# A change to a kernel

A Trainium2 kernel in raw Bass. Each change is traced through the code before it is run; then its result is given, and at the end why.

## The inputs

From the reference program:

~~~python
D_MODEL = 1024
BATCH = 1
SEQ = 1024
DEPTH = 1
DEC_BATCH = 8
DEC_SEQ = 1
PAST_LEN = 256
PAGE_SIZE = 128
N_HEADS = 8
HEAD_DIM = 64
V_DIM = 2 * HEAD_DIM
QK_WIDTH = N_HEADS * 2 * HEAD_DIM
ATTN_WIDTH = N_HEADS * V_DIM
ROPE_THETA = 10000.0
Q_BLOCK = 128
POOL_WINDOWS = (2, 4, 8, 16)
POOL_GROUPS = len(POOL_WINDOWS)
POOL_GROUP_DIM = 128
POOL_WIDTH = POOL_GROUPS * POOL_GROUP_DIM
POOL_OUT_DIM = D_MODEL // POOL_GROUPS
POOL_BUF = max(POOL_WINDOWS) - 1
N_BRANCHES = 2
IN_COLS = 2 * QK_WIDTH + ATTN_WIDTH + POOL_WIDTH + N_BRANCHES * D_MODEL
N_GROUPS = 4
EXPERTS_PER_GROUP = 4
N_EXPERTS = N_GROUPS * EXPERTS_PER_GROUP
TOP_K_IN_GROUP = 2
EXPERT_FF = D_MODEL // 4
LN_EPS = 1e-5
SUBLN_EPS = 1e-5
N_MOD = 6
kernel_name = "hybrid_pool_diffattn_hmoe_decode_step"
~~~

The reference program's inputs, by name, type and shape:

~~~text
x_prompt: float32 [1, 1024, 1024]
x_sample: float32 [8, 1, 1024]
cache_k: float32 [1, 20, 128, 8, 2, 64]
cache_v: float32 [1, 20, 128, 8, 128]
state_pool: float32 [1, 8, 15, 512]
page_table: int32 [8, 2]
c_prompt: float32 [1, 1024]
c_sample: float32 [8, 1024]
w_ada: float32 [1, 1024, 6144]
b_ada: float32 [1, 6144]
w_in: float32 [1, 1024, 5632]
lambda_q1: float32 [1, 64]
lambda_k1: float32 [1, 64]
lambda_q2: float32 [1, 64]
lambda_k2: float32 [1, 64]
subln_g: float32 [1, 128]
w_pool: float32 [1, 4, 128, 256]
pool_scale: float32 [1, 1024]
w_out: float32 [1, 1024, 1024]
ln1_g: float32 [1, 1024]
ln1_b: float32 [1, 1024]
w_group: float32 [1, 1024, 4]
b_group: float32 [1, 4]
w_router: float32 [1, 1024, 16]
b_router: float32 [1, 16]
w_e_gate: float32 [1, 16, 1024, 256]
w_e_up: float32 [1, 16, 1024, 256]
w_e_down: float32 [1, 16, 256, 1024]
ln2_g: float32 [1, 1024]
ln2_b: float32 [1, 1024]
~~~

## The kernel

This version passes the check below. Parts that the changes do not touch are left out, as marked.

~~~python
from contextlib import ExitStack
import numpy as np
import concourse.bass as bass
from concourse import mybir
F32 = mybir.dt.float32
F32R = mybir.dt.float32r
BF16 = mybir.dt.bfloat16
I32 = mybir.dt.int32
U32 = mybir.dt.uint32
ALU = mybir.AluOpType
ACT = mybir.ActivationFunctionType
AX = mybir.AxisListType
P = 128
D = 1024
KC = D // P
SEQ = 1024
NS = 8
T = SEQ + NS
PIECE = T // 3
NT = SEQ // P
H = 8
# ... lines 22 to 36 left out
SLOT_TILES = (2 * T + NE * (P - 1)) // P
# ... lines 38 to 43 left out
for _n, _w in (("ident", 128), ("mask", 128), ("tri", 128), ("half", 2), ("lane", 8), ("delta", 64), ("coef_a", 1), ("coef_b", 1),
               ("corr", 64), ("sel", 8), ("tok", 9), ("start", SLOT_TILES), ("valid", 9), ("dec", 4), ("eps", 1), ("ones", 128), ("row", 128)):
# ... lines 46 to 49 left out
def constants():
# ... lines 51 to 68 left out
    valid = np.ones((P, NT + 1))
# ... lines 70 to 72 left out
    put("eps", EPS)
    put("ones", 1.0)
# ... lines 75 to 81 left out
    def __init__(self, sem, per, first=0):
        self.sem, self.per, self.first = sem, per, first
    def wait(self, eng, h, k):
        eng.wait_ge(self.sem, h * self.per + (self.first + k + 1))
    def wait_first(self, eng, k):
        eng.wait_ge(self.sem, k + 1)
class Again:
    def __init__(self, sem, last):
        self.sem, self.last = sem, last
    def wait(self, eng, value):
        eng.wait_ge(self.sem, self.last + value)
class Chain:
    def __init__(self, eng, sem):
        self.eng, self.sem, self.base, self.n = eng, sem, 0, 0
# ... lines 96 to 118 left out
def _build(nc, ctx, I, O):
# ... lines 120 to 123 left out
    def dram(name, shape, dt=F32):
        return nc.dram_tensor(name, shape, dt, kind="Internal").ap()
# ... lines 126 to 145 left out
    def const(name):
        a, b = CONST_COLS[name]
        return cst[:, a:b]
    ident, ones = const("ident"), const("ones")
    S = ctx.enter_context(nc.psum_tensor("S", [P, 2048], F32))
    T0 = ctx.enter_context(nc.psum_tensor("T0", [P, 512], F32))
    AB = ctx.enter_context(nc.psum_tensor("AB", [P, 1024], F32))
    OB = ctx.enter_context(nc.psum_tensor("OB", [P, 512], F32))
    TB = [T0, AB[:, 0:512]]
    PB = AB[:, 512:1024]
    Sb = [S[:, 512 * i:512 * i + 512] for i in range(4)]
# ... lines 157 to 171 left out
    sE = smp.take(16, 8, 2)
    sT = smp.take(32, 2, 16)
    wsum = smp.take(16, 2, 8)
    dgw = smp.take(8)
    stat = smp.take(12, 2, 6)
    mv = smp.take(2)
    rstd1 = smp.take(1)
    pt = sb("pt", [1, 16], I32)
    mod_d = dram("mod_d", [9, NMOD * D])
# ... lines 181 to 186 stand in the diff
    x_p = I["x_prompt"].rearrange("b s d -> (b s) d")
    x_s = I["x_sample"].rearrange("b s d -> (b s) d")
    w_in = I["w_in"][0].rearrange("(k p) n -> p k n", p=P)
    w_ada = I["w_ada"][0].rearrange("(k p) n -> p k n", p=P)
    y_p = O[0].rearrange("b s d -> (b s) d")
    y_s = O[1].rearrange("b s d -> (b s) d")
    nk_p = O[2].rearrange("l b (t p) h m d -> (l b) p t h (m d)", p=P)
    nv_p = O[3].rearrange("l b (t p) h d -> (l b) p t h d", p=P)
    nk_s = O[5].rearrange("l b s h m d -> (l s) b h (m d)")
# ... lines 196 to 207 left out
    cossin = f.take(2 * T, 2, T)
# ... lines 209 to 234 left out
    hT = [r.take(KC * T, KC, T) for _ in range(2)]
# ... lines 236 to 252 left out
    f.take(2 * T)
    ubuf = [f.take(16 + T) for _ in range(2)]
    sA = f.take(16 + SEQ)
    sB = f.take(16 + SEQ)
    pooled = f.take(T)
    poolo = [f.take(T) for _ in range(2)]
# ... lines 259 to 269 left out
    plr = [r1.take(T) for _ in range(2)]
# ... lines 271 to 288 left out
    f.take(2 * T)
# ... lines 290 to 292 left out
    gate0 = [f.take(PIECE) for _ in range(2)]
    gate1 = f.take(T)
    poolc = f.take(T)
    O32 = f.take(T)
    sqr = f.take(T)
# ... lines 298 to 300 left out
    q32, k32, v32 = f.take(T), f.take(T), f.take(T)
    assert f.at - 3 * T >= ada_one + KC * AW // 2 - KC * P
    swp = [f.take(PIECE) for _ in range(2)]
# ... lines 304 to 311 left out
    qb = sqr[:, 0:1024].rearrange("p (b f) -> p b f", b=8)
# ... lines 313 to 318 left out
    def ev(name, per, first=0):
        return Event(sem(name), per, first)
    s_ready, smax, exp_done, comb = ev("s_ready", 8), ev("smax", 8), ev("exp_done", 8), ev("comb", 8)
    t_ready, wt_hi, wt_lo, pv_done = ev("t_ready", 10), ev("wt_hi", 10), ev("wt_lo", 10), ev("pv_done", 10)
    o_copied = ev("o_copied", 4)
    kt_ready, kt_copied = ev("kt_ready", 5), ev("kt_copied", 5)
    qk_hi, qk_lo, v_hi, v_lo = ev("qk_hi", 1), ev("qk_lo", 1), ev("v_hi", 1), ev("v_lo", 1)
    sT_done, sT_ready = ev("sT_done", 1), ev("sT_ready", 1)
    q_st, qb_landed = sem("q_stored"), sem("q_everywhere")
    smx_done, sexp_done, pn_done = ev("smx_done", 1), ev("sexp_done", 1), ev("pn_done", 1)
# ... lines 329 to 335 stand in the diff
    poolc_landed = sem("poolc_landed")
    mg_st = sem("merged_stored")
    kout_st, vout_st, kvs_st = sem("kout_stored"), sem("vout_stored"), sem("kvs_stored")
    def at(a, n=D):
        return F[:, a:a + n]
    mt32 = [at(a).rearrange("p (k n) -> p k n", k=KC) for a in (0, 1024, 2064)]
    x3 = [at(3088), at(4112)]
    y3 = at(5136)
    x1t = [at(6160), at(17128)]
    g1b, l1g, l1b, sc2b, sh2b = at(7872), at(18160), at(16096), at(19192), at(20216)
# ... lines 346 to 358 left out
    lanes_ready, lanes_copied = Again(pnT_ready.sem, H), Again(w8_done.sem, H)
    assert f.at <= NF - 18 * SLOT_TILES - P
    r3 = Pool_(R, NR)
    wo = [r3.take(KC * D, KC, D) for _ in range(2)]
    r3.at = 2 * KC * T
    mhl = [[r3.take(D, KC, P) for _ in range(2)] for _ in range(3)]
    WB = [AB[:, :], S[:, 0:1024], S[:, 1024:2048]]
    off3 = resum[:, 0:1]
    TABLES = 13
    def at3(n):
        t = NT if n == 0 else n - 1
        return t, NS if n == 0 else P
# ... lines 371 to 377 stand in the diff
    m_hi, m_lo = sem("m_hi"), sem("m_lo")
    wout_ready, wout_used = sem("wout_ready"), sem("wout_used")
    var_done, std_done = sem("var_done"), sem("std_done")
    h2_done = sem("h2_done")
    x1_st, h2_st = [sem(f"x1_st{i}") for i in range(2)], [sem(f"h2_st{i}") for i in range(2)]
    h2T_ready, h2T_copied, rl_ready = sem("h2T_ready"), sem("h2T_copied"), sem("rl_ready")
    x1_ready = sem("x1_ready")
    w12 = sb("w12", [P, 18], F32)
    w1c, w2c = w12[:, 0:9], w12[:, 9:18]
    slot = [sb(f"slot{i}", [P, 9], U32) for i in range(2)]
# ... lines 388 to 456 left out
    x5_landed = [Again(ld_c, 48), Again(ld_x, 16 * 9), Again(ld_small, 16 * 8)]
    y5_landed = [Again(s_, 16 * (SLOT_TILES // 2)) for s_ in xg_landed] + [Again(sem(f"y5_landed{i}"), 0) for i in range(2, NT + 1)]
    out_st = Again(stT_ready, 1)
    tab5 = sem("tab5")
    mul5, sum5 = Again(h_full, 16), Again(ld_pool, 16)
    square_done, std5, mean_done, total_done = Again(h_hi, 17), Again(h_lo, 16), Again(xT_done, 16), Again(modT_copied, EARLY)
    out_ready, unit5 = Again(ada_done, NADA), Again(uT_copied, 8)
# ... lines 464 to 474 left out
        h, c = chunk_of(g // 3)
        return h, 3 * c + g % 3
    def step_pieces(h, i):
        first = 9 + 15 * h
        if h == H - 1:
            return [first + j for j in ((0,), (1,), (2,), (3,), (4, 5), (), (), ())[i]]
        return [first + j for j in ((0, 1), (2, 3), (4, 5), (6, 7), (8, 9), (10,), (11, 12), (13, 14))[i]]
    PBANK = (PB, TB[1])
    UBANK = (TB[1], TB[1], TB[1], Sb[0])
# ... lines 484 to 490 stand in the diff
        eng.wait_ge(w_hi.sem, U_CHUNKS + s + 1)
        eng.wait_ge(w_lo.sem, U_CHUNKS + s + 1)
    def raw_landed(s):
        return 16 * (U_CHUNKS // 2 + s // 2 + 1)
    def copied(eng, g):
        eng.wait_ge(piece_copied.sem, 3 * U_CHUNKS + g + 1)
    def ready(eng, g):
        eng.wait_ge(piece_ready.sem, 3 * U_CHUNKS + g + 1)
    def block_rows(h, i):
# ... lines 500 to 508 left out
    def _(sp):
        with nc.allow_non_contiguous_dma(reason="small tables by feature"):
# ... lines 511 to 515 left out
            def ada(n):
# ... lines 517 to 522 left out
                sp.dma_start(badab[b][0:9, 0:AW], I["b_ada"][:, col:col + AW].to_broadcast([9, AW])).then_inc(ld_ada[b], 16)
# ... lines 524 to 536 left out
            for m, name in enumerate(("lambda_q1", "lambda_k1", "lambda_q2", "lambda_k2")):
                sp.dma_start(lamv[:, m, :], I[name].to_broadcast([P, 64])).then_inc(ld_small, 16)
# ... lines 539 to 573 left out
            def swap(g):
                h, n = kind(g)
                turn = 6 * h + n
                cols = slice((n % 3) * PIECE, (n % 3 + 1) * PIECE)
# ... lines 578 to 589 left out
                kt_copied.wait(sp, h, 1)
                sp.dma_start(nk_p[0, :, :, h:h + 1, :].rearrange("p t a d -> p t (a d)"), kout).then_inc(kout_st, 16)
                kt_copied.wait(sp, h, 4)
                sp.dma_start(nv_p[0, :, :, h:h + 1, :].rearrange("p t a d -> p t (a d)"), vt32).then_inc(vout_st, 16)
                sp.dma_start(nk_s[0, :, h:h + 1, :].rearrange("b a d -> b (a d)"), kso).then_inc(kvs_st, 16)
                sp.dma_start(nv_s[0, :, h:h + 1, :].rearrange("b a d -> b (a d)"), vso).then_inc(kvs_st, 16)
            def merged_stored(h):
                merged.wait(sp, h, 0)
                sp.dma_start(mg_d[h], poolc).then_inc(mg_st, 16)
            def queries_stored(h):
# ... lines 600 to 611 stand in the diff
                if k >= 5:
                    sp.wait_ge(wo_lo, k - 4)
                    sp.wait_ge(wo_hi, k - 4)
                sp.dma_start(wo32[b], wov[:, k, :]).then_inc(wo_landed[b].sem, 16)
            def columns3(n):
                b, (t, rows) = n % 3, at3(n)
                heads = 7 if n < 4 else 8
                if n >= 4:
                    sp.wait_ge(mg_st, 16 * H)
                if n >= 3:
# ... lines 622 to 631 left out
            def first_w_out():
# ... lines 633 to 639 left out
                table(brg[:, 0:4], I["b_group"].to_broadcast([P, 4]))
                table(brg[:, 4:20], I["b_router"].to_broadcast([P, 16]))
# ... lines 642 to 646 left out
            def first_columns():
                columns3(0)
                columns3(1)
                table(g1b, mod_d[0:1, 2 * D:3 * D].to_broadcast([P, D]))
            def last_tables():
# ... lines 652 to 654 left out
                table(l1b, I["ln1_b"].to_broadcast([P, D]))
# ... lines 656 to 662 left out
                for k, dst, src in ((5, l1g, I["ln1_g"]), (6, sc2b, mod_d[0:1, 4 * D:5 * D]), (7, sh2b, mod_d[0:1, 3 * D:4 * D])):
                    sp.wait_ge(wo_hi, k + 1)
                    sp.wait_ge(wo_lo, k + 1)
                    table(dst, src.to_broadcast([P, D]))
# ... lines 667 to 673 left out
            page_of = [sp.value_load(pt[0:1, n:n + 1], min_val=0, max_val=N_PHYS - 1) for n in range(16)]
            sp.wait_ge(ada_done, NADA)
            pages(0, ck, k_landed)
            sp.wait_ge(u_st, 16 * 8)
            for b in range(3):
                sp.wait_ge(ada_st[b], 16 * ABUF[EARLY:].count(b))
            queries_everywhere(0)
            for h in range(H):
                for i in range(8):
                    if i == 1:
# ... lines 684 to 689 stand in the diff
                        merged_stored(h - 1)
                    if i == 5:
                        if h < H - 1:
                            queries_everywhere(h + 1)
                        if h:
                            sp.wait_ge(mg_st, 16 * h)
                        else:
                            for b in range(2):
                                sp.wait_ge(pool_st[b], 16 * 4)
                        sp.dma_start(poolc, pool_d[h]).then_inc(poolc_landed, 16)
# ... lines 700 to 765 left out
            sp.dma_start(g2b, mod_d[0:1, 5 * D:6 * D].to_broadcast([P, D])).then_inc(tab5, 16)
            sp.dma_start(l2g, I["ln2_g"].to_broadcast([P, D])).then_inc(tab5, 16)
            sp.dma_start(l2b, I["ln2_b"].to_broadcast([P, D])).then_inc(tab5, 16)
# ... lines 769 to 786 left out
            for t in range(NT + 1):
                out_ready.wait(sp, t + 1)
                sp.dma_start(y_p[t * P:(t + 1) * P, :] if t < NT else y_s, ya[t][0:P if t < NT else NS, :]).then_inc(out_st.sem, 16)
                if t == 2:
                    sp.dma_start(x5[NT][0:NS, :], x1_d[SEQ:T, :]).then_inc(x5_landed[2].sem, 16)
# ... lines 792 to 794 left out
    def _(pe):
        mm, tr = nc.tensor.matmul, nc.tensor.transpose
        def mm3(out, w, m, start=True, stop=True):
            mm(out, w[0], m[1], start=start, stop=False)
            mm(out, w[1], m[0], start=False, stop=False)
            return mm(out, w[0], m[0], start=False, stop=stop)
        pe.wait_ge(ld_c, 48)
        pe.wait_ge(silu_done, 1)
        for k in range(KC):
            last = tr(TB[0][:, 9 * k:9 * k + 9], crow[0:9, k * P:(k + 1) * P], ident[0:9, 0:9])
        last.then_inc(cT_done, 1)
        pe.wait_ge(cT_copied, 1)
        def ada(n, bank):
            pe.wait_ge(ld_ada[ABUF[n]], 32 * ada_turn(n))
            for k in range(KC):
                for j in range(LANES):
                    last = mm(bank[32 * j:32 * j + 9, 0:LW], sTc[:, k, :], adaw[ABUF[n]][:, k, LW * j:LW * j + LW],
                              start=(k == 0), stop=(k == KC - 1), skip_group_check=True)
# ... lines 813 to 820 left out
        def x_columns(q):
            for m in range(4 * q, 4 * q + 4):
# ... lines 823 to 826 left out
                for t in range(4):
                    last = tr(TB[m % 2][:, t * P:(t + 1) * P], xr[:, 4 * (m % 2) + t, (m // 2) * P:(m // 2 + 1) * P], ident)
                last.then_inc(xT_done, 1)
        for n in range(EARLY):
            if n >= 4:
                pe.wait_ge(ada_row, n - 3)
            ada(n, Sb[n % 4])
# ... lines 834 to 843 left out
        def late(n):
# ... lines 845 to 847 left out
            bank = Sb[2 + n % 2]
            for k in range(KC):
                for j in range(LANES):
                    last = mm(bank[32 * j:32 * j + 9, 0:LW], sTc[:, k, :], adaw[ABUF[n]][:, k, LW * j:LW * j + LW],
                              start=(k == 0), stop=(k == KC - 1), skip_group_check=True)
# ... lines 853 to 856 left out
        def piece(b, s, bank, low):
            x = [t[:, :, s * PIECE:(s + 1) * PIECE] for t in hT]
            for k in range(KC):
                mm(bank[:, 0:PIECE], whl[b][0][:, k, :], x[1][:, k, :], start=(k == 0), stop=False)
                mm(bank[:, 0:PIECE], whl[b][0][:, k, :], x[0][:, k, :], start=False, stop=False)
            low()
            for k in range(KC):
                last = mm(bank[:, 0:PIECE], whl[b][1][:, k, :], x[0][:, k, :], start=False, stop=(k == KC - 1))
            return last
        def state_columns():
            pe.wait_ge(ld_pool, 16)
            for g in range(4):
                last = tr(TB[0][:, 120 * g:120 * g + 120], stt[0:120, g * P:(g + 1) * P], ident[0:120, 0:120])
            last.then_inc(stT_ready, 1)
        def turn_u(g):
# ... lines 872 to 875 left out
            tr(UBANK[g][0:NS, P:2 * P], ubuf[g % 2][:, 16 + SEQ:16 + T], ident).then_inc(uT_ready, 1)
        def pooling(g):
            pe.wait_ge(pool_split, 2 * (g + 1))
            pe.wait_ge(pl_hi, 2 * (g + 1))
            for c in range(2):
                for s in range(3):
# ... lines 882 to 884 left out
                    mm3(POOLBANK[n][:, 0:PIECE], [w[:, c * P:(c + 1) * P] for w in wpr],
                        [x[:, s * PIECE:(s + 1) * PIECE] for x in plr]).then_inc(pool_ready, 1)
        for g in range(4):
            w_hi.wait_first(pe, g)
            for s in range(3):
# ... lines 890 to 892 left out
                piece(g % 2, s, Sb[n % 2], lambda: w_lo.wait_first(pe, g)).then_inc(piece_ready.sem, 1)
# ... lines 894 to 913 left out
        def kv_rows(h, n):
# ... lines 915 to 919 left out
            bank = Sb[1 + 2 * (n % 2)]
# ... lines 921 to 924 left out
            else:
                tr(bank[0:NS, 0:P], k32[:, SEQ:T], ident)
                last = tr(bank[0:NS, P:2 * P], v32[:, SEQ:T], ident)
            last.then_inc(kt_ready.sem, 1)
        def scores(h, i):
            if i:
                exp_done.wait(pe, h, i - 1)
            else:
                qk_hi.wait(pe, h, 0)
                qk_lo.wait(pe, h, 0)
                if h:
                    exp_done.wait(pe, h - 1, 7)
            if i == 4 and h:
                ln_done.wait(pe, h - 1, 1)
            L = (i + 1) * P
            for a in range(0, L, 512):
                n = min(512, L - a)
                for x, y in ((0, 1), (1, 0), (0, 0)):
                    for m in range(2):
                        half = slice(HD * m, HD * m + HD)
                        mm(S[:, m * SEQ + a:m * SEQ + a + n], qhl[x][half, i * P:(i + 1) * P], khl[y][half, a:a + n],
                           start=(x == 0 and y == 1), stop=(x == 0 and y == 0), skip_group_check=True)
            for m in range(2):
                last = mm(S[:, m * SEQ + i * P:m * SEQ + L], identb[:, :], maskb[:, :], start=False, stop=True, skip_group_check=True)
            last.then_inc(s_ready.sem, 1)
        def turn(h, n):
            p, g = group(n)
            if g == 0:
                comb.wait(pe, h, 2 * p + 1)
            if n == 1 and h:
                ln_done.wait(pe, h - 1, 2)
            if n == 0:
                if h:
                    wt_lo.wait(pe, h - 1, 9)
            elif n == 3:
                sexp_done.wait(pe, h, 0)
            elif n == 5:
                w8_done.wait(pe, h, 0)
            elif n == 6:
                osT_copied.wait(pe, h, 0)
            else:
                wt_lo.wait(pe, h, n - 1)
            below = ((0, 0), (0, 1), (1, 1)) if g == p else ((0, 0), (0, 1), (1, 0), (1, 1))
            for place, (j, t) in enumerate(below):
                last = tr(TB[0][:, place * P:(place + 1) * P],
                          block_rows(h, 2 * p + t)[:, (2 * g + j) * P:(2 * g + j + 1) * P], ident)
            last.then_inc(t_ready.sem, 1)
        def product(h, n):
            p, g = group(n)
            if n == 0:
                v_lo.wait(pe, h, 0)
                if h:
                    o_copied.wait(pe, h - 1, 3)
            elif g == 0:
                o_copied.wait(pe, h, p - 1)
            wt_lo.wait(pe, h, n)
            for j in range(2):
                skip = P if g == p and j == 1 else 0
                last = mm3(OB[:, skip:256], [v[:, 2 * g + j, :] for v in vhl], [w[:, 256 * j:256 * j + 256 - skip] for w in wt[n % 2]],
                           start=(g == 0 and j == 0), stop=(g == p and j == 1))
            last.then_inc(pv_done.sem, 1)
        def squares(h):
# ... lines 987 to 999 stand in the diff
            for j in range(2):
                tr(TB[0][0:16, j * P:(j + 1) * P], sT[:, j, :], ident)
            mm(TB[0][0:16, PAST:PAST + 1], sE[:, :, :], ones[:, 0:1], start=True, stop=True).then_inc(sT_ready.sem, 1)
        def page_columns(h):
            pn_done.wait(pe, h, 0)
            wt_lo.wait(pe, h, 4)
            for j in range(2):
                tr(TB[0][:, j * 16:j * 16 + 16], ps32[0:16, j * P:(j + 1) * P], ident[0:16, 0:16])
            mm(TB[0][0:NS, 32:33], const("sel")[0:16, :], ps32[0:16, PAST:PAST + 1], start=True, stop=True).then_inc(pnT_ready.sem, 1)
        def page_values(h):
            w8_done.wait(pe, h, 0)
            wt_lo.wait(pe, h, 5)
            pe.wait_ge(v_landed, (h + 1) * 256)
            mm(TB[0][0:NS, 0:P], dgw[0:NS, :], vso, start=True, stop=False, skip_group_check=True)
            for r in range(4):
                for j in range(4):
                    last = mm(TB[0][32 * j:32 * j + NS, 0:P], W8[:, 4 * r + j, :], KV[:, 4 * r + j, :],
                              start=(r == 0 and j > 0), stop=(r == 3), skip_group_check=True)
            last.then_inc(os_ready.sem, 1)
        def sample_columns(h):
            os_copied.wait(pe, h, 0)
            mm(TB[0][:, 0:NS], os32, const("lane"), start=True, stop=True).then_inc(osT_ready.sem, 1)
        def unit(n, k, halves=(0, 1)):
            rows = at3(n)[1]
            if k == 0:
# ... lines 1025 to 1029 left out
                else:
                    exp_done.wait(pe, H - 1, 7)
                if n == 2 and 0 in halves:
                    ln_done.wait(pe, H - 1, 0)
            if k == KC - 1:
                mb_hi.wait(pe, n + 1)
                mb_lo.wait(pe, n + 1)
# ... lines 1037 to 1050 left out
        for h in range(H):
            for i in range(8):
# ... lines 1053 to 1055 left out
                def filler():
                    if todo:
                        todo.pop(0)()
                scores(h, i)
                if i == 0:
                    filler()
# ... lines 1062 to 1068 left out
                    filler()
# ... lines 1070 to 1078 left out
                if i == 1:
                    if h:
                        turn(h - 1, 8)
                    filler()
                    if h:
                        product(h - 1, 8)
                        turn(h - 1, 9)
                    filler()
                    if h:
                        product(h - 1, 9)
# ... lines 1089 to 1097 stand in the diff
                    filler()
                if i == 4:
                    turn(h, 1)
                    filler()
                    product(h, 1)
                    turn(h, 2)
                    filler()
                    product(h, 2)
                if i == 5:
                    page_rows(h)
                    filler()
                if i == 6:
                    turn(h, 3)
                    filler()
                    product(h, 3)
                    turn(h, 4)
                    filler()
                    product(h, 4)
                    page_columns(h)
                if i == 7:
                    turn(h, 5)
                    filler()
                    product(h, 5)
                    page_values(h)
                    filler()
# ... lines 1123 to 1141 left out
        def project(n, q, ks):
# ... lines 1143 to 1147 left out
            if n == 3 and ks[-1] == KC - 1:
                mb_hi.wait(pe, 4)
                mb_lo.wait(pe, 4)
# ... lines 1151 to 1164 left out
        def router(n):
# ... lines 1166 to 1169 left out
            for r in range(2):
                for j in range(4):
                    last = mm(lane_bank[n % 2][32 * j:32 * j + 32, 0:rows], wrg_wide[4 * r + j], h2T[:, 4 * r + j, 0:rows],
                              start=(r == 0), stop=(r == 1), skip_group_check=True)
            last.then_inc(lanes_ready.sem, 1)
        def logits(n):
            t, rows = at3(n)
            lanes_copied.wait(pe, n + 1)
            mm(OB[0:rows, 20 * t:20 * t + 20], lane_sum[n % 2][:, 0:rows], lane_sel, start=True, stop=True, skip_group_check=True).then_inc(rl_ready, 1)
# ... lines 1179 to 1197 left out
        turn_rows3(8, 1, Sb[0])
# ... lines 1199 to 1202 left out
        mm(TB[1][:, 0:160], onesb[:, :], Mb[:, :], start=True, stop=True)
        mm(T0[:, 0:160], trib[:, :], Mb[:, :], start=True, stop=True).then_inc(pos_ready, 1)
        for c in range(2):
            pe.wait_ge(onehots, c + 1)
            for t in range(NT + 1):
                n, rows = 9 * c + t, P if t < NT else NS
                last = mm(OB[:, 0:SLOT_TILES], row_hot[0:rows, n, :], tile_tok[0:rows, n, :], start=(n == 0), stop=(n == 17))
        last.then_inc(idx_ready, 1)
        stage_end(pe, 1)
        def turn_rows(n, b, landed, later):
# ... lines 1213 to 1215 left out
            for k in range(KC):
                last = tr(TB[k // 4][:, (k % 4) * P:(k % 4 + 1) * P], xg[b][:, k * P:(k + 1) * P], ident)
# ... lines 1218 to 1220 left out
        def gate_up(n, b, later):
# ... lines 1222 to 1225 left out
            for q in range(2):
# ... lines 1227 to 1229 left out
                for k in range(4 * q, 4 * q + 4):
                    last = mm3(Sb[b], [x[:, k, :] for x in hg[b]], [w[:, k, :] for w in gu[b]], start=(k == 0), stop=(k == KC - 1))
# ... lines 1232 to 1239 left out
        def down(n, b, later):
# ... lines 1241 to 1246 left out
            for q in range(2):
                for c in range(2):
                    last = mm3(Sb[2 + q], [a[:, c, :] for a in aT], [w[:, c, 512 * q:512 * q + 512] for w in dn[b]],
                               start=(c == 0), stop=(c == 1))
            last.then_inc(dn_used, 1)
        def tile4(n, b, landed, before, more=True):
# ... lines 1253 to 1260 left out
        for c in range(2):
            for t in range(NT + 1):
                n, rows = 9 * c + t, P if t < NT else NS
                last = mm(PB[:, 0:SLOT_TILES], row_hot[0:rows, n, :].bitcast(F32), tile_w[0:rows, n, :], start=(n == 0), stop=(n == 17))
# ... lines 1265 to 1277 left out
        for t in range(NT + 1):
# ... lines 1279 to 1283 left out
            for q in range(2):
                cols = slice(512 * q, 512 * q + 512)
                mm(bank[0:rows, cols], aident[0:rows, 0:rows], x5[t][0:rows, cols], start=True, stop=False)
            mul5.wait(pe, t + 1)
            for q in range(2):
                cols = slice(512 * q, 512 * q + 512)
                last = mm(bank[0:rows, cols], ident[0:rows, 0:rows], ya[t][0:rows, cols], start=False, stop=True)
            last.then_inc(sum5.sem, 1)
    @block.scalar
    def _(act):
# ... lines 1294 to 1297 left out
        def act_(out, in_, func=ACT.Copy, **kw):
            return nc.scalar.activation(out, in_, func, **kw)
# ... lines 1300 to 1309 left out
        for m in range(16):
            h_hi_part(m)
            if m == 11:
                act.wait_ge(lam_sum, 1)
                act_(lamt[:, 0:2], lamt[:, 2:4], ACT.Exp).then_inc(lam_exp, 1)
                w_split(0)
        act.wait_ge(hs_ready, 1)
        act_(hT[0][:, :, SEQ:T], hs32).then_inc(h_hi, 1)
# ... lines 1318 to 1335 left out
        def pool_rows(g):
            for c in range(2):
# ... lines 1338 to 1340 left out
                for s in range(3):
                    n = 3 * ch + s
                    act.wait_ge(pool_ready, n + 1)
                    act_(poolo[c][:, s * PIECE:(s + 1) * PIECE], POOLBANK[n][:, 0:PIECE], ACT.Copy, scale=pscale[:, ch:ch + 1])\
# ... lines 1345 to 1347 left out
        def late(n):
# ... lines 1349 to 1351 left out
            for j in range(LANES):
                last = act_(modrow[ABUF[n]][0:9, LW * j:LW * j + LW], Sb[2 + n % 2][32 * j:32 * j + 9, 0:LW])
            last.then_inc(late_copied, 1)
        def split(s):
            act.wait_ge(w_landed[s % 2], raw_landed(s))
            if s >= 2:
                ready(act, 3 * (s - 2) + 2)
            act_(whl[s % 2][0], wraw2[s % 2]).then_inc(w_hi.sem, 1)
        def take(g):
            h, n = kind(g)
            cols = slice((n % 3) * PIECE, (n % 3 + 1) * PIECE)
# ... lines 1363 to 1369 stand in the diff
                if h < H - 1:
                    merged.wait(act, h - 1, 0)
                else:
                    kt_ready.wait(act, h, 4)
            ready(act, g)
            bank = PBANK[g % 2][:, 0:PIECE]
            if n < 9:
                act_((q32, k32, v32)[n // 3][:, cols], bank).then_inc(piece_copied.sem, 1)
            elif n < 12:
                turn = 3 * h + n - 9
# ... lines 1380 to 1386 left out
                act_(gate0[turn % 2] if h < H - 1 else q32[:, cols], bank, ACT.Tanh, scale=0.5).then_inc(piece_copied.sem, 1)
            else:
                act_((gate1 if h < H - 1 else k32)[:, cols], bank, ACT.Tanh, scale=0.5).then_inc(piece_copied.sem, 1)
            if g % 3 == 2 and g // 3 + 2 < N_CHUNKS and g != 8:
                split(g // 3 + 2)
        def rows(h, n):
# ... lines 1393 to 1402 left out
            bank = Sb[1 + 2 * (n % 2)]
# ... lines 1404 to 1408 left out
        def operands_qk(h):
# ... lines 1410 to 1412 left out
            act_(qhl[0], q32[:, 0:SEQ], ACT.Copy, scale=SCALE)
            act_(khl[0], k32[:, 0:SEQ]).then_inc(qk_hi.sem, 1)
        def operands_v(h):
# ... lines 1416 to 1418 left out
            act_(vhl[0], vt32).then_inc(v_hi.sem, 1)
        def exps(h, i):
# ... lines 1421 to 1424 left out
            act_(Pr[:, 0, 0:L], S[:, 0:L], ACT.Exp, bias=nmax[:, 0:1], accum_out=esum[:, 0:1])
            act_(Pr[:, 1, 0:L], S[:, SEQ:SEQ + L], ACT.Exp, bias=nmax[:, 1:2], accum_out=esum[:, 1:2]).then_inc(exp_done.sem, 1)
        def weights(h, n):
# ... lines 1428 to 1430 left out
            act_(wt[n % 2][0][:, 0:turned(n)], TB[0][:, 0:turned(n)]).then_inc(wt_hi.sem, 1)
        def outputs(h, p):
            pv_done.wait(act, h, (p + 1) * (p + 2) // 2 - 1)
            if p == 0 and h:
                merged.wait(act, h - 1, 0)
            act_(O32[:, 256 * p:256 * p + 256], OB[:, 0:256]).then_inc(o_copied.sem, 1)
        def squares(h):
            o_copied.wait(act, h, 3)
            osT_copied.wait(act, h, 0)
            if h < H - 1:
# ... lines 1441 to 1449 stand in the diff
            smx_done.wait(act, h, 0)
            act_(ps32[0:16, 0:PAST + 1], TB[0][0:16, 0:PAST + 1], ACT.Exp, scale=SCALE, bias=snm[0:16, :], accum_out=sss[0:16, :]).then_inc(sexp_done.sem, 1)
        def sample_rows(h):
            os_ready.wait(act, h, 0)
            for j in range(4):
                last = act_(os32[32 * j:32 * j + NS, :], TB[0][32 * j:32 * j + NS, 0:P])
            last.then_inc(os_copied.sem, 1)
        def sample_columns(h):
            osT_ready.wait(act, h, 0)
            act_(O32[:, SEQ:T], TB[0][:, 0:NS]).then_inc(osT_copied.sem, 1)
# ... lines 1460 to 1471 left out
        def last_hi(n):
            t, rows = at3(n)
            act_(mhl[n % 3][0][:, 7, 0:rows], poolc[:, t * P:t * P + rows]).then_inc(mb_hi.sem, 1)
# ... lines 1475 to 1477 left out
        for g in range(4):
# ... lines 1479 to 1483 left out
            for s in range(3):
                n = 3 * g + s
                piece_ready.wait_first(act, n)
                act_(ubuf[g % 2][:, 16 + s * PIECE:16 + (s + 1) * PIECE], Sb[n % 2][:, 0:PIECE]).then_inc(piece_copied.sem, 1)
# ... lines 1488 to 1508 left out
        for h in range(H):
            for i in range(8):
                todo = step_pieces(h, i)
                def filler():
                    if todo:
                        take(todo.pop(0))
                if i == 0:
# ... lines 1516 to 1518 left out
                    filler()
# ... lines 1520 to 1523 left out
                    filler()
                    for n in range(2, 5):
                        rows(h, n)
                if i == 1:
                    if h:
                        weights(h - 1, 8)
                    exps(h, i)
                    filler()
                    if h:
                        weights(h - 1, 9)
                    filler()
                if i == 2:
                    if h:
                        outputs(h - 1, 3)
                        squares(h - 1)
                    exps(h, i)
# ... lines 1540 to 1550 stand in the diff
                    outputs(h, 0)
                    weights(h, 1)
                    exps(h, i)
                    filler()
                    weights(h, 2)
                    filler()
                    if h == H - 1:
                        w_out_hi(0)
                if i == 5:
                    outputs(h, 1)
                    exps(h, i)
                    page_exps(h)
                    filler()
# ... lines 1564 to 1567 left out
                if i == 6:
                    weights(h, 3)
                    exps(h, i)
                    filler()
                    weights(h, 4)
                    filler()
# ... lines 1574 to 1577 left out
                if i == 7:
# ... lines 1579 to 1582 left out
                    filler()
                    outputs(h, 2)
                    sample_rows(h)
                    filler()
# ... lines 1587 to 1596 left out
        inverse_rms(H - 1)
# ... lines 1598 to 1607 left out
        def deviation(n):
            rows = at3(n)[1]
            act.wait_ge(var_done, n + 1)
            act_(rstd1[0:rows, :], mv[0:rows, 1:2], ACT.Sqrt, bias=const("eps")[0:rows, :]).then_inc(std_done, 1)
        def normal(n):
# ... lines 1613 to 1616 left out
            act_(x1t[n % 2][0:rows, :], y3[0:rows, :], ACT.Identity, scale=rstd1[0:rows, :], bias=off3[0:rows, :]).then_inc(norm3_done.sem, 1)
# ... lines 1618 to 1701 left out
        columns(8, 1, Sb[0])
# ... lines 1703 to 1705 left out
        act_(rt36[0], rt36[1], ACT.Exp).then_inc(route_exp_done, 1)
        act.wait_ge(route_exp, 2)
        act_(r9[2], r9[3], ACT.Exp).then_inc(route_exp_done, 1)
# ... lines 1709 to 1716 left out
        def silu4(n, b, later):
# ... lines 1718 to 1720 left out
            act_(silu, Sb[b][:, 0:FF], ACT.Silu).then_inc(silu_ok, 1)
        def rows_out(n, b, i, st):
# ... lines 1723 to 1725 left out
            act_(yv[b], S[:, 1024:2048], ACT.Copy, scale=wslot[:, bass.ds(i + b * HALF, 1)] if not isinstance(i, int) else wslot[:, i + b * HALF:i + b * HALF + 1]).then_inc(y_copied, 1)
# ... lines 1727 to 1733 left out
        def rows_hi(n, b):
            for q in range(2):
                act.wait_ge(xgT_ready, n * 2 + (q + 1))
                act_(hg[b][0][:, 4 * q:4 * q + 4, :], TB[q][:, :].rearrange("p (a b) -> p a b", a=4)).then_inc(hg_hi, 1)
# ... lines 1738 to 1743 left out
        def tile4(n, b, i, before, more=True):
# ... lines 1745 to 1776 left out
        def squared(t):
            rows = P if t < NT else NS
            mean_done.wait(act, t + 1)
            act_(WB[t % 3][0:rows, :], WB[t % 3][0:rows, :], ACT.Square, bias=nmean5[t % 3][0:rows, :], accum_out=square5[t % 3][0:rows, :]).then_inc(square_done.sem, 1)
            square_done.wait(act, t + 1)
            act_(rstd5[t % 3][0:rows, :], square5[t % 3][0:rows, :], ACT.Sqrt, scale=1.0 / D, bias=const("eps")[0:rows, :]).then_inc(std5.sem, 1)
        act_(rstd5[0], const("eps"), ACT.Sqrt)
# ... lines 1784 to 1789 left out
    def _(dve):
# ... lines 1791 to 1803 left out
        V(nc.vector.tensor_copy(maskb[:, :], const("mask")))
        V(nc.vector.tensor_copy(identb[:, :], ident))
        V(nc.vector.tensor_copy(trib[:, :], const("tri")))
        V(nc.vector.tensor_copy(onesb[:, :], ones))
        dve.wait_ge(cT_done, 1)
        nc.vector.tensor_copy(sTc, TB[0][:, 0:72].rearrange("p (a b) -> p a b", a=8)).then_inc(cT_copied, 1)
        def h_part(m):
# ... lines 1811 to 1813 left out
            mark(TS(h32[m % 2], TB[m % 2][:, :], modT[:, 8 + m // 2, 0:1], modT[:, m // 2, 0:1], ALU.mult, ALU.add), h_full, m + 1)
# ... lines 1815 to 1825 left out
        for n in range(EARLY):
            ada_sum(n, Sb[n % 4])
# ... lines 1828 to 1845 left out
        V(TT(coef, const("coef_b"), neglam, ALU.mult))
        V(TT(coef, coef, const("coef_a"), ALU.add))
# ... lines 1848 to 1850 left out
        V(TT(hT[1][:, :, SEQ:T], hs32, hT[0][:, :, SEQ:T].bitcast(F32), ALU.subtract))
# ... lines 1852 to 1857 left out
        mark(nc.vector.tensor_copy(stall, TB[0][:, 0:480].rearrange("p (g n) -> p g n", g=4)), stT_copied, 1)
        def pooled_rows(g, win):
# ... lines 1860 to 1866 left out
            V(TT(cur[:, 16:32], cur[:, 16:32], const("corr")[:, 16 * g:16 * g + 16], ALU.mult))
            V(STT(out=pooled[:, 0:SEQ], in0=cur[:, 16:16 + SEQ], scalar=1.0 / win, in1=ub[:, 16:16 + SEQ], op0=ALU.mult, op1=ALU.subtract))
            V(rsum(ssum, stall[:, g, :].rearrange("p (b r) -> p b r", b=NS)[:, :, 16 - win:BUF]))
            us = ub[:, 16 + SEQ:16 + T]
            V(TT(ssum, ssum, us, ALU.add))
            mark(STT(out=pooled[:, SEQ:T], in0=ssum, scalar=1.0 / win, in1=us, op0=ALU.mult, op1=ALU.subtract), pooled_done, g + 1)
# ... lines 1873 to 1878 left out
        def rope(g):
            h, n = kind(g)
            turn = 6 * h + n
            cols = slice((n % 3) * PIECE, (n % 3 + 1) * PIECE)
# ... lines 1883 to 1887 left out
        def operands_qk(h):
            piece_rope.wait(dve, h, 5)
            V(nc.vector.tensor_copy(qs, q32[:, SEQ:T]))
            V(nc.vector.tensor_copy(ks, k32[:, SEQ:T]))
# ... lines 1892 to 1894 left out
        def operands_v(h):
            v_hi.wait(dve, h, 0)
# ... lines 1897 to 1905 left out
        def combine(h, i):
            L = (i + 1) * P
            exp_done.wait(dve, h, i)
# ... lines 1909 to 1915 left out
            w = rows[:, 0:L]
            V(TS(w, Pr[:, 0, 0:L], resum[:, 0:1], None, ALU.mult))
            STT(out=w, in0=Pr[:, 1, 0:L], scalar=resum[:, 1:2], in1=w, op0=ALU.mult, op1=ALU.add).then_inc(comb.sem, 1)
        def weights(h, n):
            wt_hi.wait(dve, h, n)
            cols = slice(0, turned(n))
            TT(wt[n % 2][1][:, cols], TB[0][:, cols], wt[n % 2][0][:, cols].bitcast(F32), ALU.subtract).then_inc(wt_lo.sem, 1)
        def page_products(h):
            if h == 0:
                dve.wait_ge(u_st, 16 * 8)
# ... lines 1926 to 1932 stand in the diff
                row = qb[:, 4 * q:4 * q + 4, :].rearrange("p b (o f) -> p b o f", o=1).to_broadcast([P, 4, 2, P])
                TT(kv, kv, row, ALU.mult).then_inc(qbc_used.sem, 1)
        def page_scores(h):
            qbc_used.wait(dve, h, 1)
            for j in range(PAGES):
                V(rsum(sT[:, j, :].rearrange("p (b m) -> p b m", m=2),
                       KV.rearrange("p (b j) (m d) -> p b j m d", j=2, m=2)[:, :, j]))
            V(TT(qs, qs, ks, ALU.mult))
            TT(sE, qs.rearrange("p (b o) -> p b o", o=1).to_broadcast([P, 8, 2]),
               const("half").rearrange("p (o m) -> p o m", o=1).to_broadcast([P, 8, 2]), ALU.mult).then_inc(sT_done.sem, 1)
        def page_max(h):
            sT_ready.wait(dve, h, 0)
            V(rmax(snm[0:16, :], TB[0][0:16, 0:PAST + 1]))
# ... lines 1946 to 1951 left out
        def page_columns(h):
            pnT_ready.wait(dve, h, 0)
            V(rsum(wsum.rearrange("p j b -> p (j b)"), TB[0][:, 0:32].rearrange("p (n m) -> p n m", m=2)))
            V(TT(W8.rearrange("p (b j) c -> p b j c", j=2),
                 const("delta").rearrange("p (b o c) -> p b o c", b=8, o=1).to_broadcast([P, 8, 2, 8]),
                 wsum.rearrange("p j (b o) -> p b j o", o=1).to_broadcast([P, 8, 2, 8]), ALU.mult))
            TS(dgw[0:NS, :], ident[0:NS, 0:NS], TB[0][0:NS, 32:33], None, ALU.mult).then_inc(w8_done.sem, 1)
        def pool_gate(h, k):
            turn = 3 * h + k
            copied(dve, 9 + 15 * h + (k if h == H - 1 else 9 + k))
            if k == 0:
                dve.wait_ge(poolc_landed, (h + 1) * 16)
            cols = slice(k * PIECE, (k + 1) * PIECE)
            STT(out=poolc[:, cols], in0=gate0[turn % 2] if h < H - 1 else q32[:, cols], scalar=1.0, in1=poolc[:, cols], op0=ALU.add, op1=ALU.mult).then_inc(gate0_used.sem, 1)
        def merge(h):
            copied(dve, 9 + 15 * h + (5 if h == H - 1 else 14))
            osT_copied.wait(dve, h, 0)
            sq_done.wait(dve, h, 0)
# ... lines 1970 to 1976 stand in the diff
        def tables3():
            chunk_split(dve, N_CHUNKS - 1)
            V(nc.vector.memset(rlv, 0.0))
            V(nc.vector.memset(Mb[:, :], 0.0))
            V(nc.vector.memset(segs, 1.0))
            V(nc.vector.memset(segs.rearrange("p (e j) -> p e j", e=16)[:, :, 0:1], 0.0))
            dve.wait_ge(tab_landed, 16 * TABLES)
            V(TT(lane_sel, ident[:, 0:20], ident[:, 32:52], ALU.add))
            for j in range(2, 4):
# ... lines 1986 to 1996 left out
        def last_lo(n):
            t, rows = at3(n)
            mb_hi.wait(dve, n + 1)
            TT(mhl[n % 3][1][:, 7, 0:rows], poolc[:, t * P:t * P + rows], mhl[n % 3][0][:, 7, 0:rows].bitcast(F32), ALU.subtract).then_inc(mb_lo.sem, 1)
# ... lines 2001 to 2152 left out
        V(TT(rlv[:, 0:NT, :], OB[:, 0:20 * NT].rearrange("p (t n) -> p t n", t=NT),
             brg.rearrange("p (o n) -> p o n", o=1).to_broadcast([P, NT, 20]), ALU.add))
        V(TT(rlv[0:NS, NT, :], OB[0:NS, 20 * NT:20 * NT + 20], brg[0:NS, :], ALU.add))
        def bc(a, n):
            return a.rearrange("p (t o) -> p t o", o=1).to_broadcast([P, 9, n])
        dec = const("dec").rearrange("p (o n) -> p o n", o=1).to_broadcast([P, 9, 4])
# ... lines 2159 to 2167 left out
        hg44 = oh_g.rearrange("p t (g o) -> p t g o", o=1).to_broadcast([P, 9, 4, 4])
# ... lines 2169 to 2176 left out
        for M, oh in ((M14, oh1), (M24, oh2)):
            V(TT(M, hg44, oh.rearrange("p t (o e) -> p t o e", o=1).to_broadcast([P, 9, 4, 4]), ALU.mult))
        V(TT(M12, M1, M2, ALU.add))
        mark(TT(Mb[:, :].rearrange("p (e j) -> p j e", e=16)[:, 1:10, :], M12, bc(const("valid"), 16), ALU.mult), m_mask, 1)
# ... lines 2181 to 2183 left out
        V(scan(pref, segs, TB[1][:, 0:160], 0.0, ALU.mult, ALU.add))
# ... lines 2185 to 2190 left out
        V(TT(slotf, slotf, base[:, 0:16].rearrange("p (o e) -> p o e", o=1).to_broadcast([P, 9, 16]), ALU.add))
# ... lines 2192 to 2200 left out
        tokens = const("tok").rearrange("p (t o) -> p t o", o=1).to_broadcast([P, 9, SLOT_TILES])
        V(TT(tile_hot, const("start").rearrange("p (o j) -> p o j", o=1).to_broadcast([P, 18, SLOT_TILES]),
             slot_b.to_broadcast([P, 18, SLOT_TILES]), ALU.is_equal))
        for c in range(2):
            half = slice(9 * c, 9 * c + 9)
            V(TT(row_hot[:, half, :], row_ids.rearrange("p (o r) -> p o r", o=1).to_broadcast([P, 9, P]),
                 slot_r[:, half, :].to_broadcast([P, 9, P]), ALU.is_equal))
# ... lines 2208 to 2214 left out
        TT(tile_w, tile_hot.bitcast(F32), w12[:, :].rearrange("p (n o) -> p n o", o=1).to_broadcast([P, 18, SLOT_TILES]), ALU.mult).then_inc(ws_ready, 1)
# ... lines 2216 to 2219 left out
        V(TT(tef, base[:, 1:17].rearrange("p (o e) -> p o e", o=1).to_broadcast([P, 32, 16]),
             const("start").rearrange("p (j o) -> p j o", o=1).to_broadcast([P, 32, 16]), ALU.is_le))
# ... lines 2222 to 2231 left out
        def gated(n, b, later):
# ... lines 2233 to 2235 left out
            TT(av, silu, Sb[b][:, FF:2 * FF], ALU.mult).then_inc(av_done, 1)
# ... lines 2237 to 2239 left out
        def rows_lo(n, b):
            for q in range(2):
                dve.wait_ge(hg_hi, n * 2 + (q + 1))
                TT(hg[b][1][:, 4 * q:4 * q + 4, :], TB[q][:, :].rearrange("p (a b) -> p a b", a=4),
# ... lines 2244 to 2248 left out
        def tile4(n, b, before, more=True):
# ... lines 2250 to 2396 left out
~~~

## The check

Each version is built for the chip and then run in the instruction-level simulator with its race detector on. The run must end, and the outputs must be finite and agree with the reference within bounds. A version can fail by a data race, a semaphore race, a deadlock, NaN or inf, wrong values, a read of memory that it has not written, or a refusal by the build. The simulator fills memory that was never written with NaN and refuses most reads of bytes that still belong to an earlier tile.

## Change 1, to the kernel above

~~~diff
--- before.py
+++ after.py
@@ -181,6 +181,7 @@
     pool_d = dram("pool_d", [8, P, T])
     mg_d = dram("mg_d", [8, P, T])
     q_d = dram("q_d", [H, NS * P])
+    rms_d = dram("rms_d", [H, T])
     x1_d = dram("x1_d", [T, D])
     h2_d = dram("h2_d", [T, D])
     y_d = dram("y_d", [SLOTS, D])
@@ -329,7 +330,7 @@
     qbc_used = ev("qbc_used", 2)
     pnT_ready, w8_done, os_ready, os_copied = ev("pnT_ready", 1), ev("w8_done", 1), ev("os_ready", 1), ev("os_copied", 1)
     osT_ready, osT_copied = ev("osT_ready", 1), ev("osT_copied", 1)
-    sq_done, ms_ready, ln_done, rst_done = ev("sq_done", 1), ev("ms_ready", 3), ev("ln_done", 3), ev("rst_done", 1)
+    sq_done, ms_ready, ln_done, rst_done = ev("sq_done", 1), ev("ms_ready", 1), ev("ln_done", 1), ev("rst_done", 1)
     gate0_used = ev("gate0_used", 3)
     merged = ev("merged", 1)
     k_landed, v_landed = sem("kpages_landed"), sem("vpages_landed")
@@ -371,7 +372,7 @@
     wo_landed = [Again(ld_ada[i], 32 * ABUF.count(i)) for i in range(3)] + [Again(swap_landed[i], 64 * 3 * H) for i in range(2)]
     x3_landed, X3 = pool_st, 16 * 4
     off3_done, norm3_done = Again(comb.sem, 8 * H), Again(wt_hi.sem, 10 * H)
-    mb_hi, mb_lo = Again(v_hi.sem, H), Again(qb_landed, 16 * H)
+    mb_hi, mb_lo = Again(v_hi.sem, H), Again(qb_landed, 16 * (2 * H - 1))
     wo_hi, wo_lo = sem("wo_hi"), sem("wo_lo")
     tab_landed = sem("tab_landed")
     m_landed = [Again(sem(f"m_landed{i}"), 0) for i in range(2)] + [Again(state_st, 16)]
@@ -484,7 +485,7 @@
     POOLBANK = [(TB[0], OB, PB)[n % 3] for n in range(18)] + [(TB[0], OB)[n % 2] for n in range(18, 24)]
     def late_after(n):
         return [EARLY + 2 + n + (n > 5) + (n > 8) + e for e in range(2 if n in (5, 8) else 1)]
-    SQBANK = (Sb[1], Sb[3], TB[0])
+    QUARTER = T // 4
     SQLAST = (Sb[2], OB, TB[0])
     LAST = 9 + 15 * (H - 1)
     def chunk_split(eng, s):
@@ -600,12 +601,17 @@
                 piece_rope.wait(sp, h, 2)
                 sp.dma_start(q_d[h].rearrange("(b f) -> f b", b=NS), q32[:, SEQ:T]).then_inc(q_st, 16)
             def queries_everywhere(h):
-                sp.wait_ge(q_st, 16 * (h + 1))
+                sp.wait_ge(q_st, 16 * max(2 * h, 1))
                 if h >= 1:
                     qbc_used.wait(sp, h - 1, 1)
                 if h >= 2:
                     merged.wait(sp, h - 2, 0)
                 sp.dma_start(sqr[:, 0:1024], q_d[h:h + 1].to_broadcast([P, NS * P])).then_inc(qb_landed, 16)
+            def rms_everywhere(h):
+                rst_done.wait(sp, h, 0)
+                sp.dma_start(rms_d[h].rearrange("(q n) -> q n", q=4), sqr[0:P:32, 0:QUARTER]).then_inc(q_st, 16)
+                sp.wait_ge(q_st, 16 * (2 * h + 3))
+                sp.dma_start(sqr, rms_d[h:h + 1].to_broadcast([P, T])).then_inc(qb_landed, 16)
             wov = I["w_out"][0].rearrange("(k p) n -> p k n", p=P)
             def w_out_chunk(k):
                 b = k % 5
@@ -684,6 +690,8 @@
                         rows_stored(h)
                         if h == H - 1:
                             first_w_out()
+                    if i == 3 and h:
+                        rms_everywhere(h - 1)
                     if i == 3 and h < H - 1:
                         queries_stored(h + 1)
                     if i == 4 and h:
@@ -987,13 +995,16 @@
             sq_done.wait(pe, h, 0)
             if h < H - 1:
                 kt_copied.wait(pe, h + 1, 4)
-                wt_lo.wait(pe, h + 1, 0)
-            else:
-                wt_lo.wait(pe, h, 9)
-                o_copied.wait(pe, h, 3)
-                exp_done.wait(pe, h, 7)
+                for q in range(4):
+                    last = mm(Sb[1][32 * q:32 * q + 32, 0:QUARTER], ones[:, 0:32], sqr[:, q * QUARTER:(q + 1) * QUARTER],
+                              start=True, stop=True, skip_group_check=True)
+                last.then_inc(ms_ready.sem, 1)
+                return
+            wt_lo.wait(pe, h, 9)
+            o_copied.wait(pe, h, 3)
+            exp_done.wait(pe, h, 7)
             for c in range(3):
-                mm((SQBANK if h < H - 1 else SQLAST)[c][:, 0:PIECE], ones, sqr[:, c * PIECE:(c + 1) * PIECE], start=True, stop=True).then_inc(ms_ready.sem, 1)
+                mm(SQLAST[c][:, 0:PIECE], ones, sqr[:, c * PIECE:(c + 1) * PIECE], start=True, stop=True).then_inc(ms_ready.sem, 1)
         def page_rows(h):
             sT_done.wait(pe, h, 0)
             wt_lo.wait(pe, h, 2)
@@ -1089,9 +1100,9 @@
                 if i == 2:
                     turn(h, 0)
                     filler()
-                    filler()
                     if h:
                         squares(h - 1)
+                    filler()
                 if i == 3:
                     filler()
                     product(h, 0)
@@ -1363,7 +1374,7 @@
             if n in (0, 3) and h:
                 qk_lo.wait(act, h - 1, 0)
             if n == 2 and h:
-                act.wait_ge(q_st, 16 * h)
+                act.wait_ge(q_st, 32 * h)
             if n in (3, 6) and h:
                 kt_ready.wait(act, h - 1, 4)
             if n == 12 and h:
@@ -1441,9 +1452,15 @@
                 qbc_used.wait(act, h + 1, 1)
             act_(sqr, O32, ACT.Square).then_inc(sq_done.sem, 1)
         def inverse_rms(h):
+            if h < H - 1:
+                ms_ready.wait(act, h, 0)
+                act_(sqr[:, 0:QUARTER], Sb[1][:, 0:QUARTER], ACT.Ln, scale=1.0 / P, bias=const("eps")).then_inc(ln_done.sem, 1)
+                ln_done.wait(act, h, 0)
+                act_(sqr[:, 0:QUARTER], sqr[:, 0:QUARTER], ACT.Exp, scale=-0.5).then_inc(rst_done.sem, 1)
+                return
             for c in range(3):
                 ms_ready.wait(act, h, c)
-                act_(sqr[:, c * PIECE:(c + 1) * PIECE], (SQBANK if h < H - 1 else SQLAST)[c][:, 0:PIECE], ACT.Ln, scale=1.0 / P, bias=const("eps")).then_inc(ln_done.sem, 1)
+                act_(sqr[:, c * PIECE:(c + 1) * PIECE], SQLAST[c][:, 0:PIECE], ACT.Ln, scale=1.0 / P, bias=const("eps")).then_inc(ln_done.sem, 1)
             ln_done.wait(act, h, 2)
             act_(sqr, sqr, ACT.Exp, scale=-0.5).then_inc(rst_done.sem, 1)
         def page_exps(h):
@@ -1540,11 +1557,11 @@
                     weights(h, 0)
                     filler()
                     operands_v(h)
+                    if h:
+                        inverse_rms(h - 1)
                     filler()
                 if i == 3:
                     exps(h, i)
-                    if h:
-                        inverse_rms(h - 1)
                     filler()
                     filler()
                 if i == 4:
@@ -1926,7 +1943,7 @@
                 for b in range(3):
                     dve.wait_ge(ada_st[b], 16 * ABUF[EARLY:].count(b))
                 V(nc.vector.memset(os32, 0.0))
-            dve.wait_ge(qb_landed, (h + 1) * 16)
+            dve.wait_ge(qb_landed, 16 * max(2 * h, 1))
             dve.wait_ge(k_landed, (h + 1) * 256)
             for q in range(2):
                 kv = KV[:, 8 * q:8 * q + 8, :].rearrange("p (b j) f -> p b j f", j=2)
@@ -1970,7 +1987,10 @@
             V(STT(out=O32, in0=gate1 if h < H - 1 else k32, scalar=1.0, in1=O32, op0=ALU.add, op1=ALU.mult))
             if h == H - 1:
                 tables3()
-            rst_done.wait(dve, h, 0)
+            if h < H - 1:
+                dve.wait_ge(qb_landed, 16 * (2 * h + 3))
+            else:
+                rst_done.wait(dve, h, 0)
             V(STT(out=O32, in0=sqr, scalar=sublng, in1=O32, op0=ALU.mult, op1=ALU.mult))
             gate0_used.wait(dve, h, 2)
             TT(poolc, poolc, O32, ALU.add).then_inc(merged.sem, 1)
~~~

### Trace

**Step 1. Hunks, in the diff's order.**
- Adds DRAM `rms_d` [8, 1032].
- `ms_ready` and `ln_done` drop from `per` 3 to `per` 1.
- `mb_lo` starts over `qb_landed` at 16·15 = 240 instead of 128.
- `SQBANK` is replaced by `QUARTER` = 1032 // 4 = 258.
- SP: `queries_everywhere` waits on a new `q_st` count. A new `rms_everywhere` adds one store (`q_st`) and one broadcast load into `sqr` (`qb_landed`), and is called at `i == 3 and h`.
- PE `squares`: for h < 7, four matmuls go into `Sb[1]` rows 32q, 258 columns, with one `ms_ready` increment. The call moves up one filler.
- ACT `take`: the `q_st` wait goes from `16 * h` to `32 * h`.
- ACT `inverse_rms`: for h < 7, one Ln and one Exp over 258 columns. The call moves from i = 3 to i = 2.
- DVE: `page_products` and `merge` get new `qb_landed` counts.

**Step 2. Sequence of `qb_landed`.** SP issues, in order:
- `queries_everywhere(0)`: 16
- pass 0, i = 5, `queries_everywhere(1)`: 32
- pass 1, i = 3, `rms_everywhere(0)`: 48
- pass 1, i = 5, `queries_everywhere(2)`: 64
- pass 2, `rms_everywhere(1)`: 80

`page_products(h)` asks 16·max(2h, 1): 16, 32, 64, which match. `merge(h)` asks 16·(2h + 3): 48, 80, which match. After pass 7 there are 8 query loads and 7 rms loads, so 240, the base given to `mb_lo`. Each awaited value equals everything issued up to that load, so the Trainium skill's "DMA: Bandwidth & Descriptors" warning, that a later DMA's partial increments can fill an earlier DMA's count, needs something issued beyond the awaited value. For `merge(0)` the later load `queries_everywhere(2)` first waits for `qbc_used.wait(sp, h - 1, 1)` and `merged.wait(sp, h - 2, 0)`, and `merged` of head 0 follows that merge's wait. These counts hold.

**Step 3. Sequence of `q_st` on SP.** `queries_stored(0)` gives 16; pass 0, i = 3, `queries_stored(1)` gives 32; pass 1, i = 3, the rms store gives 48, then `queries_stored(2)` gives 64; pass 2 gives 80 and 96. `rms_everywhere(h)` awaits 16·(2h + 3): 48, 80, ..., 240 for h = 6, all agreeing. `queries_everywhere(h)` awaits 16, 32, 64, 96, also agreeing. So `queries_stored(h)` for h ≥ 1 is what brings the count to 32h.

**Step 4. Which head is h in `take`?** `h, n = kind(g)`, and `(q32, k32, v32)[n // 3]` fills q, k, v for n < 9. `pool_gate(h, k)` looks for gate0 of head h at `9 + 15 * h + 9 + k` for h < 7, so offsets 0 to 8 of pass h carry q, k, v of the next head. `swap` uses `turn = 6 * h + n`, unique only if `kind` returns that next head. So g = 9, 10, 11 are (1, 0), (1, 1), (1, 2). `step_pieces(0, 0)` is [9, 10] and `step_pieces(0, 1)` is [11, 12]. ACT therefore meets (h = 1, n = 2) in pass 0 at i = 1.

**Step 5. Can `act.wait_ge(q_st, 32 * h)` be met there?**
- Piece 11 covers columns 688 to 1032 with PIECE = 344, which includes SEQ:T. The old wait of 16 covered `queries_stored(0)`, which reads `q32[:, SEQ:T]`.
- The new wait asks 32. By step 3 only `queries_stored(1)` brings the count from 16 to 32, at SP pass 0, i = 3.
- That store first runs `piece_rope.wait(sp, h, 2)` for h = 1, the rotation of the third q piece of head 1, which is piece 11.
- Piece 11 reaches `q32` only through `act_((q32, k32, v32)[n // 3][:, cols], bank).then_inc(piece_copied.sem, 1)`, which sits behind the blocked wait.
- The inner lines of `rope` are left out, but it rotates what that copy writes.

ACT waits for the store, the store for the rotation, the rotation for ACT. No `rms_everywhere` can help, since its call needs `h` ≥ 1. The cycle closes.

**Step 6. A middle head, for the same wait.** For h = 2, in pass 1 at i = 1, `q_st` stands at 32 and the wait is for 64. That value again needs `queries_stored(2)`, which needs piece (2, 2). Every head from 1 up has the same cycle.

**Step 7. `ln_done` with `per` 1.** `Event.wait` asks `h * per + k + 1`. Head 0 now raises `ln_done` to 1, with one increment per head for h < 7. `scores(h, i)` still holds `if i == 4 and h: ln_done.wait(pe, h - 1, 1)`. In pass 1 that asks 0 + 1 + 1 = 2. The second increment is head 1's Ln, which ACT issues in pass 2, after scores of pass 1 that PE has not issued. `turn` also holds `ln_done.wait(pe, h - 1, 2)`, asking 3 in pass 1. Neither wait is in the diff. This is a second, independent hang, at pass 1, i = 4.

For head 7, `ms_ready.wait(act, h, c)` asks 8, 9, 10, and seven plus three increments supply them. `ln_done.wait(act, h, 2)` asks 10, also supplied.

**Step 8. PSUM use of the moved squares.** In pass h + 1 at i = 2, `scores` writes L = 384 columns, S[:, 0:384] and S[:, 1024:1408], so `Sb[1]` (512:1024) is outside. Earlier users are the `rows` copies, covered by `kt_copied.wait(pe, h + 1, 4)`. Scores at i = 3 have L = 512 and stay outside too. The four outputs sit at partitions 0, 32, 64, 96 with 258 fp32 = 1032 bytes, inside one 2 KiB bank. These are column tiles in different quadrants; the "PSUM — Partial Sum Buffer" page allows different column tiles in one bank, and each has a single start matmul.

**Step 9. `sqr` bytes.** The in-place Ln to Exp is ordered by `ln_done.wait(act, h, 0)`, and the Ln overwrites `sqr[:, 0:258]` only after `ms_ready`, so after the last matmul. All 32 rows of a quadrant are alike, so rows 0, 32, 64, 96 give the four quarters in the order `(q n)` expects. The broadcast load follows the completed store. No fault here.

**Step 10. Weighing.** Three waits ask for counts that cannot arrive. The `q_st` one is met first, in pass 0 at piece 11, on every schedule; the `ln_done` ones would stop PE in pass 1 even without it. Nothing new touches shared memory before that point, so no race or wrong value comes earlier. The forecast is a deadlock, with ACT stopped at `act.wait_ge(q_st, 32 * h)` for h = 1.

Verdict before the run: it deadlocks (chance of passing: 3 in 100).

### Result

The version deadlocked.

~~~text
DeadlockException: Deadlock detected!
simulate(): machine quiescent with 52 timeline(s) still parked — deadlock:
  core 0 I-10498: parked on SemWait { wait: SyncWait { sync_type: semaphore, id: 170, ant_name: Some("q_stored"), wait_mode: sem_ge_imm, wait_value: Some(32), wait_reg: None }, receive_overhead_ns: 4 }
  core 0 I-12591: parked on SemWait { wait: SyncWait { sync_type: semaphore, id: 131, ant_name: Some("w_hi"), wait_mode: sem_ge_imm, wait_value: Some(10), wait_reg: None }, receive_overhead_ns: 7 }
  core 0 I-15086: parked on SemWait { wait: SyncWait { sync_type: semaphore, id: 211, ant_name: Some("h2T_ready"), wait_mode: sem_ge_imm, wait_value: Some(18), wait_reg: None }, receive_overhead_ns: 8 }
[cut]
~~~

## Trying a fix

Steps 5 and 7 found both hangs. The message's park on `q_stored` for 32 is `32 * h` at h = 1; `take` needs only `queries_stored(h - 1)`. The two printed `ln_done` waits also need repair: one needs index 0; the other guards an unused bank.

~~~diff
--- before.py
+++ after.py
@@ -944,5 +944,5 @@
                     exp_done.wait(pe, h - 1, 7)
             if i == 4 and h:
-                ln_done.wait(pe, h - 1, 1)
+                ln_done.wait(pe, h - 1, 0)
             L = (i + 1) * P
             for a in range(0, L, 512):
@@ -960,6 +960,4 @@
             if g == 0:
                 comb.wait(pe, h, 2 * p + 1)
-            if n == 1 and h:
-                ln_done.wait(pe, h - 1, 2)
             if n == 0:
                 if h:
@@ -1375,5 +1373,5 @@
                 qk_lo.wait(act, h - 1, 0)
             if n == 2 and h:
-                act.wait_ge(q_st, 32 * h)
+                act.wait_ge(q_st, 16 * max(2 * h - 2, 1))
             if n in (3, 6) and h:
                 kt_ready.wait(act, h - 1, 4)
~~~

The `q_st` waits become 16, 32, 64, up to 192, each reached by the previous head's query store; later stores follow the wait. PE asks `ln_done` for h, and the single Ln of head h - 1 supplies it before scores reuse `Sb[1]`. `TB[0]` no longer holds squares before head 7. Left-out waits on the changed counts, or a left-out DVE order that closes a cycle with the new load, remain the main risk, but a pass is likely. Chance of passing: 85 in 100.

The patched version passed the check.

The pass confirms the counts and cures both hangs, with the smaller Ln and the broadcast kept; no hunk was tested alone, and the patched version was not run on a chip. "guards an unused bank" is wrong: `turn` still writes `TB[0]`; only the squares of heads 0 to 6 left it. The deleted wait gives up no order, since `scores(h, 4)` on the same engine already waits for that Ln. The risk about left-out lines did not show.

## Why change 1 failed

The rule comes from the code: before `q32` is overwritten, the store to await is the previous head's, which the new numbering leaves at 32(h-1), or at 16 for h = 1. Before the change, `16 * h` named that store.

For the second hang, an index in `Event.wait` must stay below `per` for any head that another follows; only the last head may go past it, as head 7 does. With `per` 3, indices 1 and 2 named real Ln results; with `per` 1, only index 0 names one for heads 0 to 6.

A chip would hang too: the store that raises the count to 32 lies behind the wait that asks for 32 (not run).

The trace in hindsight. The forecast was right, by the real cause. Step 5 decided it: it names the wait, the only store that could satisfy it and the piece that store needs. Steps 2 and 3 hold when recounted: 15 loads give 240, and the `q_st` sequence runs 16 to 96 through pass 2.

Steps 4 and 5 inferred what `kind` and `rope` do, since some of the lines behind them are left out; the message settles the stalled wait, not those bodies. Step 7's second fault never ran here, and the patched version lacks it: one wait now has index 0 and the other is gone. Steps 8 and 9 are borne out as far as the simulator goes by the patched version passing.

To carry over. When an added DMA increments a semaphore already counted per head, renumber every wait by naming the one transfer it must follow: a wait before overwriting a buffer follows the store that reads the old contents, here the previous head's, not the store of the data about to be written. When an event's `per` shrinks, recompute every wait that still uses an index of 1 or more, including those outside the edited functions.
